# A change to a kernel

A Trainium2 kernel in raw Bass. Each change is traced through the code before it is run; then its result is given, and at the end why.

## The inputs

From the reference program:

~~~python
D_MODEL = 1024
BATCH = 1
SEQ = 512
DEPTH = 2
HEAD_DIM = 64
N_HEADS = 16
D_MIX = N_HEADS * HEAD_DIM
N_HEADS_A = 8
N_KV_A = 2
WINDOW = 128
N_HEADS_B = 4
MOBA_BLOCK = 256
MOBA_TOPK = 3
N_HEADS_C = 4
C_KV_LATENT = 128
N_IDX_HEADS = 4
IDX_DIM = 64
DSA_TOPK = 256
D_FF = 2816
N_BUCKETS = 32
MAX_DISTANCE = 128
RMS_EPS = 1e-6
Q_BLOCK = 128
A_Q = N_HEADS_A * HEAD_DIM
A_KV = N_KV_A * HEAD_DIM
B_QKV = N_HEADS_B * HEAD_DIM
C_Q = N_HEADS_C * HEAD_DIM
C_QIDX = N_IDX_HEADS * IDX_DIM
COL_SIZES = (A_Q, A_KV, A_KV, B_QKV, B_QKV, B_QKV, C_Q, C_KV_LATENT, C_QIDX, IDX_DIM, N_IDX_HEADS)
D_IN = A_Q + 2 * A_KV + 3 * B_QKV + C_Q + C_KV_LATENT + C_QIDX + IDX_DIM + N_IDX_HEADS
GRID_W = 64
CTX_LEN = 256
A_HEADS = 8
A_KV_HEADS = 2
A_WINDOW = 128
A_BLOCK = 128
B_HEADS = 8
NA_ROWS = 8
NA_COLS = 16
QA_W = A_HEADS * HEAD_DIM
KVA_W = A_KV_HEADS * HEAD_DIM
QKVB_W = B_HEADS * HEAD_DIM
EVEN_IN = QA_W + 2 * KVA_W + 3 * QKVB_W
EVEN_OUT = (A_HEADS + B_HEADS) * HEAD_DIM
def setup_inputs(seed=0):
    out = dict(first_inputs(seed))
    for name, value in second_inputs(seed + 1).items():
        if name != "x":
            out[name + "_2"] = value
    return out
def setup_inputs(seed=0):
    import zlib
    import numpy as np
    out = dict(_drawn_inputs(seed))
    spreads = {}
    factors = {'attn_sinks': 8.0,
     'kv_norm_c': 4.72,
     'norm_mix_2': 6.447,
     'a_q_norm_2': 8.0,
     'a_k_norm_2': 8.0,
     'a_sink_2': 8.0,
     'b_q_norm_2': 8.0,
     'b_k_norm_2': 8.0,
     'b_rpb_2': 8.0,
     'o_qa_norm_2': 8.0,
     'o_kva_norm_2': 6.425,
     'o_qn_nope_2': 8.0,
     'o_qn_rope_2': 8.0,
     'o_kn_nope_2': 8.0,
     'o_kn_rope_2': 8.0}
    for name, (base, spread) in spreads.items():
        noise = np.random.default_rng([zlib.crc32(name.encode()), seed]).standard_normal(out[name].shape)
        drawn = base * np.exp(spread * noise) if base else spread * noise
        out[name] = jnp.asarray(drawn.astype(out[name].dtype))
    for name, factor in factors.items():
        out[name] = (out[name] * factor).astype(out[name].dtype)
    return out
~~~

## The kernel

This version passes the check below. Parts that the changes do not touch are left out, as marked.

~~~python
from contextlib import ExitStack
import numpy as np
import concourse.bass as bass
from concourse import mybir
F32 = mybir.dt.float32
F32R = mybir.dt.float32r
ACT = mybir.ActivationFunctionType
ALU = mybir.AluOpType
AX = mybir.AxisListType.X
D = 1024
KC = D // 128
T = 512
CT = 256
# ... lines 14 to 33 left out
def program(nc, io):
# ... lines 35 to 41 left out
    with top:
        ps = top.enter_context(nc.psum_tensor("ps", [128, 8, 512], F32))
# ... lines 44 to 86 left out
        class Stream:
# ... lines 88 to 95 left out
            def load(self, sp, base=0, between=None):
                R = self.n_raw
                rounds, rest = divmod(self.total, R)
                def fetch(r, n):
# ... lines 100 to 102 left out
                    sp.dma_start(self.raw[:, r, :], src).then_inc(self.landed[r], 16)
# ... lines 104 to 115 left out
            def split_hi(self, act, n, i=0, step=0):
# ... lines 117 to 120 left out
                if n >= H:
                    act.wait_ge(self.used, n - H + 1 + i * step)
                act.activation(self.hi[:, n % H, :], self.raw[:, n % R, :], ACT.Copy).then_inc(self.hi_done, 1)
            def split_lo(self, dve, n, i=0, step=0):
                if n >= self.total:
                    return
                dve.wait_ge(self.hi_done, n + 1 + i * step)
                dve.tensor_tensor(self.lo[:, n % self.n_hl, :], self.raw[:, n % self.n_raw, :],
                                  self.hi[:, n % self.n_hl, :].bitcast(F32), ALU.subtract
                                  ).then_inc(self.lo_done, 1)
# ... lines 131 to 145 left out
        class Norm:
# ... lines 147 to 153 left out
            def scalar(self, act, src_ready=None):
                sq, root, h = self.tmp["sq"], self.tmp["root"], self.tmp["h"]
                for c in range(self.nk):
# ... lines 157 to 160 left out
                    act.activation(sq[:, c % 2, 0:self.n], self.src(c), ACT.Square).then_inc(self.sq_done, 1)
                act.wait_ge(self.sum_done, self.nk)
                act.activation(root[:, 0:self.n], self.acc(), ACT.Ln, bias=eps[:, 0:1],
                               scale=1.0 / (128 * self.nk)).then_inc(self.root_done, 1)
# ... lines 165 to 175 left out
            def tensor(self, pe):
                for c in range(self.nk):
                    pe.wait_ge(self.sq_done, c + 1)
                    pe.matmul(self.acc(), ones[:, :], self.tmp["sq"][:, c % 2, 0:self.n], start=(c == 0),
                              stop=(c == self.nk - 1)).then_inc(self.sum_done, 1)
            def vector(self, dve):
                inv, h = self.tmp["inv"], self.tmp["h"]
                def scale(c):
                    dve.scalar_tensor_tensor(out=h[:, c % 3, 0:self.n], in0=self.src(c), scalar=self.gain(c),
                                             in1=inv[:, 0:self.n], op0=ALU.mult, op1=ALU.mult
                                             ).then_inc(self.scaled, 1)
# ... lines 187 to 204 left out
        class Lift:
# ... lines 206 to 211 left out
            def split(self, act, c, x_ready=None):
# ... lines 213 to 218 left out
                act.activation(self.tmp["sq"][:, c % 2, :], self.x[:, c, :], ACT.Square).then_inc(self.sq_done, 1)
            def rest(self, dve, c):
# ... lines 221 to 224 left out
                if c >= 1:
                    dve.wait_ge(self.sq_done, c + 1)
# ... lines 227 to 235 left out
            def inverse_root(self, act):
# ... lines 237 to 240 left out
                act.activation(self.inv, self.tmp["root"], ACT.Exp, scale=-0.5).then_inc(self.inv_done, 1)
        class Squares:
# ... lines 243 to 245 left out
            def split(self, act, c, x_ready):
# ... lines 247 to 251 left out
                m.then_inc(self.sq_done, 1)
            def rest(self, dve, c):
                if c == 0:
                    return
                dve.wait_ge(self.sq_done, c + 1)
# ... lines 257 to 269 left out
        class FinalSquares:
# ... lines 271 to 273 left out
            def split(self, act, c, x_ready):
# ... lines 275 to 277 left out
                act.activation(self.tmp["sq"][:, c % 2, :], X[:, c, :], ACT.Square).then_inc(self.sq_done, 1)
            def rest(self, dve, c):
                dve.wait_ge(self.sq_done, c + 1)
# ... lines 281 to 293 left out
        class Scales:
# ... lines 295 to 299 left out
            def roots(self, act, which=None):
                which = range(len(self.parts)) if which is None else which
                for p in which:
                    part = self.parts[p]
                    act.activation(part["root"], part["sum"], ACT.Ln, bias=part.get("bias", eps[:, 0:1]),
                                   scale=1.0 / (128 * part["nk"])).then_inc(self.root_done, 1)
                for p in which:
                    part = self.parts[p]
                    act.wait_ge(self.root_done, p + 1)
                    act.activation(part["inv"], part["root"], ACT.Exp, scale=-0.5).then_inc(self.inv_done, 1)
            def held(self, m):
                return self.ring[m % len(self.ring)][:, 0:self.parts[self.steps[m][0]]["n"]]
            def high(self, act, m):
# ... lines 313 to 315 left out
                if part["shift"] is None:
                    act.activation(part["h"](0, c), self.held(m), ACT.Copy).then_inc(self.hi_done, 1)
# ... lines 318 to 320 left out
            def scale(self, dve, m):
                p, c = self.steps[m]
                part = self.parts[p]
                if c == 0:
                    dve.wait_ge(self.inv_done, p + 1)
                if m >= len(self.ring):
                    dve.wait_ge(self.lo_done, m - len(self.ring) + 1)
                dve.scalar_tensor_tensor(out=self.held(m), in0=part["src"](c), scalar=part["gain"](c), in1=part["inv"],
                                         op0=ALU.mult, op1=ALU.mult).then_inc(self.scaled, 1)
# ... lines 330 to 353 left out
            def ready(self, pe, p, c):
                pe.wait_ge(self.lo_done, sum(part["nk"] for part in self.parts[:p]) + c + 1)
        def two_tiles(pe, st, n, streams, bank, h_ready):
            st.ready(pe, n + 1)
            for s, stream in enumerate(streams):
                hh, hl = stream["h"]
                for kk in range(KC):
                    h_ready(pe, s, kk)
                    for k in range(2):
                        m = mm3(pe, ps[:, bank(k, s), 0:stream["n"]], st.at(n + k, kk * 128, kk * 128 + 128),
                                (hh[:, kk, :], hl[:, kk, :]), kk == 0, kk == KC - 1)
                        if s == len(streams) - 1 and kk == KC - 1:
                            m.then_inc(st.used, 1)
        class Mlp:
# ... lines 368 to 409 left out
            def tensor(self, pe, h_ready):
                st = self.st
                def first_pair():
# ... lines 413 to 415 left out
                    for kk in range(KC):
                        pe.wait_ge(self.lift.lo_done, kk + 1)
                        for k in range(2):
                            m = mm3(pe, ps[:, self.up_bank(0, k), :], st.at(self.up_tile(0, k), kk * 128, kk * 128 + 128),
                                    (hh[:, kk, :], hl[:, kk, :]), kk == 0, kk == KC - 1)
                            if kk == KC - 1:
                                m.then_inc(st.used, 1)
                    self.lift.sums(pe)
                def up(c, i, u):
# ... lines 425 to 429 left out
                    for k in range(2 if c == 0 else 0, self.up):
# ... lines 431 to 441 left out
                        m.then_inc(st.used, 1)
                def down(c, i, u):
# ... lines 444 to 447 left out
                    for g in range(2):
                        n = self.down_tile(c, g)
                        st.ready(pe, n, i, step)
                        for q in range(4):
# ... lines 452 to 461 left out
                            m.then_inc(self.down_done if q < 3 else st.used, 1)
# ... lines 463 to 467 left out
            def scalar(self, act):
# ... lines 469 to 484 left out
                def up(c, i, u):
                    step = u * self.per
                    for j in range(self.up):
                        n = self.up_tile(c, j)
                        st.split_hi(act, n + st.n_hl, i, step)
                        act.wait_ge(st.used, n + 1 + i * step)
# ... lines 491 to 512 left out
            def vector(self, dve):
# ... lines 514 to 521 left out
                def gated(c, i, u):
# ... lines 523 to 526 left out
                    for k in range(self.up):
# ... lines 528 to 530 left out
                        if k % 2 == 0:
                            dve.wait_ge(st.used, n + 1 + i * step)
# ... lines 533 to 538 left out
                        if k % 2:
                            dve.wait_ge(st.used, n + 1 + i * step)
# ... lines 541 to 562 left out
                def down(c, i, u):
                    step = u * self.per
                    for g in range(2):
                        n = self.down_tile(c, g)
                        for q in range(4):
                            if q < 3:
                                dve.wait_ge(self.down_done, 3 * (2 * c + g) + q + 1 + i * (6 * u))
                            else:
                                dve.wait_ge(st.used, n + 1 + i * step)
# ... lines 572 to 584 left out
                        st.split_lo(dve, n + st.n_hl, i, step)
# ... lines 586 to 588 left out
        class Project:
# ... lines 590 to 592 left out
            def tensor(self, pe, o_ready):
                o_ready(pe)
                for g in range(2):
                    for p in range(4):
# ... lines 597 to 609 left out
                        m.then_inc(self.st.used, 1)
            def bank(self, g, q, s):
                return q + 4 * (g if len(self.streams) == 1 else s)
            def scalar(self, act, tail=None):
                for n in range(8):
                    self.st.split_hi(act, self.n0 + n + self.st.n_hl)
# ... lines 616 to 620 left out
            def vector(self, dve, tail=None):
# ... lines 622 to 632 left out
                for n in range(8):
                    if n % 4 == 3:
# ... lines 635 to 639 left out
                        dve.wait_ge(self.st.used, self.n0 + n + 1)
                        update(n, 3)
                    self.st.split_lo(dve, self.n0 + n + self.st.n_hl)
# ... lines 643 to 649 left out
        class Attention:
            def __init__(self, S, tmp, units, groups, turns, q_wide=None, ahead=2, wide_by_act=True):
                self.wide_by_act = wide_by_act
                self.units, self.groups, self.turns, self.tmp, self.q_wide = units, groups, turns, tmp, q_wide
# ... lines 654 to 673 left out
                self.sinks_before = [sum(g["minus_sinks"] is not None for g in groups[:k]) for k in range(len(groups) + 1)]
# ... lines 675 to 695 left out
            def tensor(self, pe, ready):
# ... lines 697 to 710 left out
                def turn(g, p, bank, k):
                    pe.wait_ge(self.out_done, g + 1)
                    if k:
                        pe.wait_ge(self.chunk_lo, k - (bank != 6 + g % 2))
                    for j in range(4):
                        m = pe.transpose(ps[:, bank, 128 * j:128 * j + 128], self.turns[g][4 * p + j][0], ident[:, :])
                    m.then_inc(self.chunk_turned, 1)
# ... lines 718 to 745 left out
                for u in range(len(units) + 1):
# ... lines 747 to 751 left out
                    for step in self.turn_steps.get(u, ()):
                        turn(*step)
            def copy_pt(self, eng, copy, t, sem):
# ... lines 755 to 758 left out
                copy(self.tmp["pt"][:, u % 2, 128 * b:128 * (b + nb)], ps[:, 4 + t % 2, 0:128 * nb]).then_inc(sem, 1)
            def scalar(self, act, ready=None):
                tmp, units = self.tmp, self.units
                def exp(u):
# ... lines 763 to 768 left out
                    act.activation(self.row(u, 0, n), self.row(u, 0, n), ACT.Exp,
                                   bias=tmp["nm"][:, u % 16:u % 16 + 1], scale=-1.0,
                                   accum_out=tmp["sums"][:, u % 16:u % 16 + 1]).then_inc(self.exped, 1)
                    g = u // 8
                    if u % 8 == 7 and self.groups[g]["minus_sinks"] is not None:
                        act.wait_ge(self.arg_done, self.sinks_before[g] + 1)
                        act.activation(tmp["es"][:, :], tmp["arg"][:, :], ACT.Exp).then_inc(self.sink_done, 1)
                def widen(u):
# ... lines 777 to 781 left out
                    act.activation(self.q_wide[r, u % 4, :], units[u]["q"], ACT.Copy).then_inc(self.q_ready, 1)
# ... lines 783 to 789 left out
                for u in range(len(units) + 1):
                    for t in self.range_of(u) if u < len(units) else ():
                        if t % 2 == 0:
                            self.copy_pt(act, lambda o, i: act.activation(o, i, ACT.Copy), t, self.by_act)
                    widen(u + 4)
                    exp(u + self.ahead)
                    for g, p, bank, k in self.turn_steps.get(u, ()):
                        act.wait_ge(self.chunk_turned, k + 1)
                        for j in range(4):
                            m = act.activation(self.turns[g][4 * p + j][1], ps[:, bank, 128 * j:128 * j + 128], ACT.Copy)
# ... lines 800 to 811 left out
            def vector(self, dve, before_unit=None, ready=None):
                tmp, units = self.tmp, self.units
                def bias(u):
# ... lines 815 to 835 left out
                    if u % 8 == 7 and self.groups[g]["minus_sinks"] is not None:
# ... lines 837 to 840 left out
                        dve.tensor_tensor(tmp["arg"][:, :], tmp["nm"][:, r:r + 8], self.groups[g]["minus_sinks"],
                                          ALU.subtract).then_inc(self.arg_done, 1)
                def normalise(g):
# ... lines 844 to 846 left out
                    if self.groups[g]["minus_sinks"] is not None:
# ... lines 848 to 854 left out
                    if self.groups[g]["free_after"] is not None:
                        dve.wait_ge(self.chunk_turned, self.groups[g]["free_after"])
                    out, shape = self.groups[g]["out"], self.groups[g]["shape"]
# ... lines 858 to 867 left out
                for u in range(len(units) + 1):
# ... lines 869 to 874 left out
                    for g, p, bank, k in (*(self.turn_steps.get(u - 1, ())),
                                          *(self.turn_steps.get(u, ()) if u == len(units) else ())):
# ... lines 877 to 888 left out
        class FinalNorm:
            SUM, ROOT, OUT, FREE = 9, 10, 11, 13
            def __init__(self, S, tmp, bank):
                self.sq, self.acc, self.root, self.inv = tmp
                self.bank = bank
                self.sq_done, self.acc_done, self.sum_done = S("x_sq"), S("x_acc"), S("x_sum")
# ... lines 895 to 899 left out
            def scalar(self, act, i):
                if i == self.ROOT:
                    act.wait_ge(self.sum_done, 1)
                    act.activation(self.root, ps[:, self.bank, :], ACT.Ln, bias=eps[:, 0:1], scale=1.0 / D
                                   ).then_inc(self.root_done, 1)
                    act.wait_ge(self.root_done, 1)
                    act.activation(self.inv, self.root, ACT.Exp, scale=-0.5).then_inc(self.inv_done, 1)
                if i == self.FREE:
                    act.wait_ge(self.out_done, KC)
            def vector(self, dve, i):
                if 1 <= i <= KC:
# ... lines 911 to 914 left out
                    dve.tensor_tensor(dst, X[:, c, :], X[:, c, :], ALU.mult).then_inc(self.sq_done, 1)
                    if c:
                        dve.wait_ge(self.sq_done, c + 1)
# ... lines 918 to 923 left out
        class HeadTiles:
            def __init__(self, S, work, st, items, rot=None, cos=None, sin=None, beside=None):
                self.items, self.st, self.w, self.rot, self.cos, self.sin = items, st, work, rot, cos, sin
                self.beside = beside
                self.projected, self.sq_done, self.raw_done, self.sum_done = S("proj"), S("hsq"), S("raw"), S("hsum")
# ... lines 929 to 931 left out
                self.parts = [sum(not x["tiles"] for x in items[:k]) for k in range(len(items) + 1)]
# ... lines 933 to 938 left out
            def tensor(self, pe):
                items, w = self.items, self.w
                for i in range(len(items) + 2):
                    if i < len(items):
                        if i >= 2:
                            pe.wait_ge(self.raw_done, i - 1)
                        items[i]["project"](pe, i, self.st.used if items[i]["tiles"] else self.projected)
                    if 1 <= i <= len(items) and not items[i - 1]["plain"]:
                        k, it = i - 1, items[i - 1]
                        pe.wait_ge(self.sq_done, self.norms[k] + 1)
# ... lines 949 to 962 left out
            def scalar(self, act):
                items, w = self.items, self.w
                for i in range(len(items) + 1):
                    if i < len(items):
                        it = items[i]
                        for n in it["tiles"]:
                            self.st.split_hi(act, n + self.st.n_hl)
                        if it["tiles"]:
                            act.wait_ge(self.st.used, it["tiles"][-1] + 1)
                        else:
                            act.wait_ge(self.projected, self.parts[i] + 1)
                        if it["plain"]:
                            for dst, src, scale in it["copies"](i):
                                m = act.activation(dst, src, ACT.Copy, scale=scale)
                        else:
                            if self.norms[i] >= 2:
                                act.wait_ge(self.sum_done, self.norms[i] - 1)
                            act.activation(w["sq"][:, self.norms[i] % 2, 0:it["n"]], self.bank(i, 0, it["n"]), ACT.Square
                                           ).then_inc(self.sq_done, 1)
                            if self.norms[i] >= 2:
                                act.wait_ge(self.t_done, self.norms[i] - 1)
                            m = act.activation(w["raw"][:, self.norms[i] % 2, 0:it["n"]], self.bank(i, 0, it["n"]), ACT.Copy)
                        m.then_inc(self.raw_done, 1)
                    if i >= 1 and not items[i - 1]["plain"]:
# ... lines 987 to 990 left out
                        act.activation(w["root"][:, 0:it["n"]],
                                       ps[:, 4:6, :].rearrange("p a n -> p (a n)")[:, 0:it["n"]], ACT.Ln,
                                       bias=eps[:, 0:1], scale=it["scale"]).then_inc(self.root_done, 1)
# ... lines 994 to 996 left out
                        act.activation(w["inv"][:, 0:it["n"]], w["root"][:, 0:it["n"]], ACT.Exp, scale=-0.5
                                       ).then_inc(self.inv_done, 1)
                    self.beside.scalar(act, i)
            def vector(self, dve):
                items, w = self.items, self.w
                for i in range(len(items) + 2):
                    if i < len(items):
                        for n in items[i]["tiles"]:
                            self.st.split_lo(dve, n + self.st.n_hl)
                    if 1 <= i <= len(items) and not items[i - 1]["plain"]:
# ... lines 1007 to 1009 left out
                        dve.wait_ge(self.raw_done, k + 1)
                        if it["rope"]:
                            if k >= 1 and self.ropes[k - 1]:
                                dve.wait_ge(self.out_done, self.ropes[k - 1])
                            dve.scalar_tensor_tensor(out=w["t"][:, self.norms[k] % 2, 0:n], in0=w["raw"][:, self.norms[k] % 2, 0:n],
                                                     scalar=it["gain"], in1=w["inv"][:, 0:n], op0=ALU.mult,
                                                     op1=ALU.mult).then_inc(self.t_done, 1)
                        else:
                            for r, dst in it["dst"]:
                                m = dve.scalar_tensor_tensor(out=dst(0, n), in0=w["raw"][r, self.norms[k] % 2, 0:n],
# ... lines 1020 to 1040 left out
            def all_out(self, eng):
                eng.wait_ge(self.raw_done, len(self.items))
# ... lines 1043 to 1046 left out
        class HeadGroups:
            RAW, ROOT = 5, 6
            BLOCKS = 6
            def __init__(self, S, work, st, items, group, values, rot, cos, sin):
                self.items, self.st, self.w, self.values = items, st, work, values
                self.rot, self.cos, self.sin = rot, cos, sin
                self.projected, self.sq_done, self.raw_done, self.sum_done = S("proj"), S("hsq"), S("raw"), S("hsum")
# ... lines 1054 to 1056 left out
                L = len(items)
                self.groups = [range(a, min(a + group, L)) for a in range(0, L, group)]
                self.ends = {g[-1]: g for g in self.groups}
                self.parts = [sum(not x["frees"] for x in items[:k]) for k in range(L + 1)]
                self.ropes = [sum(x["rope"] for x in items[:k]) for k in range(L + 1)]
                self.turn_after, at = {}, 0
                for g in self.groups:
                    for k in g:
                        if items[k]["rope"]:
                            at = max(at, g[-1] + 2 + k - g[0])
                            self.turn_after.setdefault(at, []).append(k)
            def pair(self, i, a, b):
                return ps[:, 2 * (i % 2):2 * (i % 2) + 2, :].rearrange("p a n -> p (a n)")[:, a:b]
# ... lines 1070 to 1074 left out
            def tensor(self, pe):
                items, w, L = self.items, self.w, len(self.items)
                def sums(k):
                    pe.wait_ge(self.sq_done, k + 1)
# ... lines 1079 to 1084 left out
                def turn(k):
                    r = self.ropes[k]
                    pe.wait_ge(self.t_done, k + 1)
                    if r >= 2:
                        pe.wait_ge(self.sin_done, r - 1)
                    pe.matmul(ps[:, 6 + r % 2, 0:512], self.rot, w["raw"][k % self.RAW][:, 0:512],
                              start=True, stop=True).then_inc(self.rotated, 1)
                def value_block(j):
                    if j in (0, 2):
                        pe.wait_ge(self.raw_done, L - 1 + j // 2)
# ... lines 1095 to 1097 left out
                for i in range(max(L + 1, max(self.turn_after, default=0) + 1)):
                    if i < L:
                        if i >= 2:
                            pe.wait_ge(self.raw_done, i - 1)
                        items[i]["project"](pe, i, self.st.used if items[i]["frees"] else self.projected)
                    if 1 <= i <= L:
                        if i == L:
                            value_block(0).then_inc(self.v_mm, 1)
                            value_block(1).then_inc(self.v_mm, 1)
                        sums(i - 1)
                        if i == L:
                            for j in range(2, self.BLOCKS):
                                value_block(j).then_inc(self.v_mm if j < self.BLOCKS - 1 else self.st.used, 1)
                    for k in self.turn_after.get(i, ()):
                        turn(k)
            def scalar(self, act):
                items, w, L = self.items, self.w, len(self.items)
                def inverse_root(k):
                    act.wait_ge(self.root_done, k + 1)
                    root = w["root"][k % self.ROOT][:, 0:items[k]["n"]]
                    act.activation(root, root, ACT.Exp, scale=-0.5).then_inc(self.inv_done, 1)
                for i in range(L + 1):
                    if i < L:
                        it = items[i]
                        if it["frees"]:
                            act.wait_ge(self.st.used, it["frees"][-1] + 1)
                        else:
                            act.wait_ge(self.projected, self.parts[i] + 1)
                        if i >= 2:
# ... lines 1127 to 1136 stand in the diff
                        k, n = i - 1, items[i - 1]["n"]
                        act.wait_ge(self.sum_done, k + 1)
                        if k >= self.ROOT:
                            act.wait_ge(self.t_done, k - self.ROOT + 1)
                        act.activation(w["root"][k % self.ROOT][:, 0:n],
                                       ps[:, 4:6, :].rearrange("p a n -> p (a n)")[:, 0:n], ACT.Ln,
                                       bias=eps[:, 0:1], scale=items[k]["scale"]).then_inc(self.root_done, 1)
                        for e in self.ends.get(k, ()):
                            inverse_root(e)
                for j in range(self.BLOCKS):
                    if j < self.BLOCKS - 1:
                        act.wait_ge(self.v_mm, j + 1)
                    else:
                        act.wait_ge(self.st.used, self.values["tile"] + 1)
                    act.activation(self.values["dst"](j), ps[:, self.value_bank(j), :], ACT.Copy).then_inc(self.v_out, 1)
                self.st.split_hi(act, self.values["tile"] + self.st.n_hl)
            def vector(self, dve):
                items, w, L = self.items, self.w, len(self.items)
                def scale(k):
# ... lines 1156 to 1161 stand in the diff
                        return
                    for r, dst in it["dst"]:
                        m = dve.scalar_tensor_tensor(out=dst(0, n), in0=raw[r, 0:n], scalar=it["gain"][r, :],
                                                     in1=inv[r, 0:n], op0=ALU.mult, op1=ALU.mult)
                    m.then_inc(self.t_done, 1)
                def turn(k):
                    it, r, raw = items[k], self.ropes[k], w["raw"][k % self.RAW]
                    if it["rope"]:
                        if r:
                            dve.wait_ge(self.out_done, r)
                        dve.wait_ge(self.t_done, k + 1)
                        dve.tensor_tensor(w["cos"], raw[:, 0:512], self.cos, ALU.mult).then_inc(self.cos_done, 1)
                        dve.wait_ge(self.rotated, r + 1)
                        dve.tensor_tensor(w["sin"], ps[:, 6 + r % 2, 0:512], self.sin, ALU.mult).then_inc(self.sin_done, 1)
                        dve.wait_ge(self.cos_done, r + 1)
                        dve.wait_ge(self.sin_done, r + 1)
                        for rows, dst in it["dst"]:
                            m = dve.tensor_tensor(dst(0, 512), w["cos"][rows, :], w["sin"][rows, :], ALU.add)
# ... lines 1180 to 1198 stand in the diff
                eng.wait_ge(self.t_done, len(self.items))
                eng.wait_ge(self.out_done, self.ropes[-1])
            def item_out(self, eng, k):
                if self.items[k]["rope"]:
                    eng.wait_ge(self.out_done, self.ropes[k] + 1)
                else:
                    eng.wait_ge(self.t_done, k + 1)
        def setup():
            S = Sems()
            with ExitStack() as ctx:
                tab = sb(ctx, "bias_table", [33, 16])
                hot = sb(ctx, "bucket_lines", [33, 2, 640])
                line = sb(ctx, "line", [8, 2, 640])
                cond = sb(ctx, "cond", [2, D])
                cond_done = S("cond_done")
                loaded, small, line_done = S("loaded"), S("small"), S("line_done")
                line_mm, const = S("line_mm"), S("const")
                with nc.Block(no_gpsimd_drain=True) as block:
                    @block.sync
                    def _(sp):
                        for c in range(0, KC, 2):
                            sp.dma_start(X[:, c:c + 2, :], io["x"][:, c:c + 2, :]).then_inc(loaded, 16)
                        for dst, src in ((ones, "ones"), (vecs, "vecs"), (ident, "ident"), (head_ones, "head_ones")):
                            sp.dma_start(dst[:], io[src]).then_inc(loaded, 16)
                        sp.wait_ge(cond_done, 1)
                        sp.dma_start(silu_cond, cond[:]).then_inc(cond_out, 16)
                        sp.wait_ge(cond_out, 16)
                        sp.wait_ge(loaded, 16 * 8)
                    @block.scalar
                    def _(act):
# ... lines 1229 to 1279 left out
        def first_layers(ctx, shared, Hh, Hl, near, far, lv, upc, nsink, tri, QA, KD, VA, QB, KB, VB, QC, CKV, KCc, VC,
# ... lines 1281 to 1325 left out
            assert (n_mix + TRIO + 2) % st.n_hl == 0 and st.n_hl == 3
# ... lines 1327 to 1355 left out
            groups = [{"out": O[:, g % 2, :].rearrange("p (a b d) -> p a b d", a=1, d=64), "shape": (1, 8),
# ... lines 1357 to 1361 left out
            att = Attention(S, at, units, groups, turns, q_wide, 3, wide_by_act=False)
# ... lines 1363 to 1381 left out
            def conditioning_beside(half, layer):
                def sums(dve, c, k, i):
                    pair = (c - 1) // 2
                    slots = range(min(3, 24 - 5 * pair)) if c % 2 else range(3, min(5, 24 - 5 * pair))
                    made = 48 * half + 10 * pair
                    products = [(r, a) for r in slots for a in range(2)]
                    share = -(-len(products) // 4)
                    for r, a in products[share * k:share * k + share]:
                        if r == 0 and a == 0:
                            if c == 1 and isinstance(i, int):
                                dve.wait_ge(cond_in, layer * 32 + 16 * (half + 1))
                            if half or c > 1 or not isinstance(i, int):
                                dve.wait_ge(ada_kept, 5 * half + pair + i)
                        if a == 0:
                            each = 5 if r < 4 else 4
                            dve.wait_ge(ada_landed[r], layer * (32 * each) + 16 * (half * each + pair + 1) + i * 16)
# ... lines 1398 to 1402 left out
                    if c % 2 == 0 and k == 3:
                        n = min(10, 48 - 10 * pair)
                        dve.wait_ge(ada_summed, made + n + i * 10)
                        dve.tensor_copy(mod_flat[:, bass.ds(layer * 96 + 48 * half + 10 * pair + i * 10, n)],
                                        ada_sums[:, 0:n]).then_inc(ada_kept, 1)
                return sums
            with nc.Fori(0, DEPTH) as layer:
                mlp_a.beside, mlp_b.beside = conditioning_beside(0, layer), conditioning_beside(1, layer)
                with nc.Block() as block:
# ... lines 1412 to 1417 left out
                    def _(pool):
# ... lines 1419 to 1434 left out
                        def neighbourhood_biases():
                            raw, out = (flat[:, a:a + 1792].rearrange("p (b n) -> p b n", b=2) for a in (0, 2048))
                            mask = flat[:, 4096:4160]
                            def fetch(j):
                                pool.dma_start(raw[:, j % 2, :], io["near"][bass.ds(layer * 4 + j, 1)]
# ... lines 1440 to 1444 left out
                            for j in range(4):
# ... lines 1446 to 1448 left out
                                pool.tensor_tensor(out[:, j % 2, :].rearrange("p (v n) -> p v n", n=64),
                                                   mask.rearrange("p (v n) -> p v n", v=1).broadcast_to([128, 14, 64]),
                                                   raw[:, j % 2, :].rearrange("p (v n) -> p v n", n=64), ALU.subtract
# ... lines 1452 to 1479 left out
                    def _(pe):
# ... lines 1481 to 1509 left out
                        def value_trio():
                            st.ready(pe, n_mix + TRIO + 2)
                            hi, lo = st.hi, st.lo
                            for q in range(NQ):
# ... lines 1514 to 1522 left out
                                else:
                                    m.then_inc(st.used, 3)
                        def first_pair():
                            for j in range(2):
                                st.ready(pe, n_mix + j)
                            for k in range(KC):
                                pe.wait_ge(lifts[1].lo_done, k + 1)
                                for j in range(2):
                                    m = mm3(pe, ps[:, proj_bank(j), :], st.at(n_mix + j, 128 * k, 128 * k + 128),
                                            (Hh[:, k, :], Hl[:, k, :]), k == 0, k == KC - 1)
                                    if k == KC - 1:
                                        m.then_inc(st.used, 1)
                            lifts[1].sums(pe)
                        first_pair()
                        for j, (kind, dst) in enumerate(order):
# ... lines 1538 to 1552 left out
                            m.then_inc(st.used, 1)
# ... lines 1554 to 1572 left out
                    def _(act):
# ... lines 1574 to 1595 left out
                        for j, (kind, dst) in enumerate(order):
                            n = n_mix + j
                            if kind == "V":
                                if j == TRIO:
                                    for q in range(NQ):
                                        if q < NQ - 1:
                                            act.wait_ge(v_mm, q + 1)
                                        else:
                                            st.split_hi(act, n + st.n_hl)
                                            act.wait_ge(st.used, n + 3)
# ... lines 1606 to 1608 left out
                                        act.activation(VA[:, q, :], ps[:, q, 0:128], ACT.Identity, scale=own)
                                        act.activation(VB[:, q, :], ps[:, q, 128:384], ACT.Identity, scale=own
                                                       ).then_inc(evac_v, 1)
                                else:
                                    st.split_hi(act, n + st.n_hl)
                                continue
                            st.split_hi(act, n + st.n_hl)
                            if j == 1:
                                lifts[1].inverse_root(act)
                            if j == 3:
                                act.wait_ge(wi_mm, 1)
                                act.activation(WI[:, :, :], ps[:, 4, 0:16].rearrange("p (q n) -> p q n", n=4), ACT.Copy
                                               ).then_inc(wi_done, 1)
                                act.activation(inv_tok[:, :].rearrange("p (q n) -> p q n", n=1),
                                               ps[:, 4, 16:32].rearrange("p (q n) -> p q n", n=4)[:, :, 0:1], ACT.Copy
                                               ).then_inc(wi_done, 1)
                            if j == IDX_AFTER:
                                for i, (qb, _) in enumerate((q, i) for q in range(1, NQ) for i in range(4)):
# ... lines 1627 to 1630 left out
                                    act.activation(relu[:, i % 2, 0:nk], ps[:, 4 + i % 2, 0:nk], ACT.Relu, scale=1.0 / 16
# ... lines 1632 to 1636 left out
                            if j == CKV_AFTER + 1:
                                act.wait_ge(ckv_sum, 1)
                                act.activation(relu[:, 1, :], ps[:, 6, :], ACT.Ln, bias=eps[:, 0:1], scale=1.0 / 128
                                               ).then_inc(ckv_root, 1)
                                act.wait_ge(ckv_root, 1)
                                act.activation(relu[:, 0, :], relu[:, 1, :], ACT.Exp, scale=-0.5).then_inc(ckv_inv, 1)
                            if j == CKV_AFTER + 3:
                                act.wait_ge(kv_mm, 2)
                                act.activation(KCc[:, :], ps[:, 7, :], ACT.Copy).then_inc(kv_out, 1)
                                act.activation(VC[:, :, :], ps[:, 6, 0:256].rearrange("p (q n) -> p q n", n=64), ACT.Copy
# ... lines 1647 to 1652 left out
                    def _(dve):
                        dve.wait_ge(vecs_in, 16)
                        for c in range(KC):
                            lifts[0].rest(dve, c)
                            if c == 1:
                                st.split_lo(dve, 0)
                                st.split_lo(dve, 1)
                            if c == 5:
                                st.split_lo(dve, 2)
# ... lines 1662 to 1666 left out
                        for j, (kind, dst) in enumerate(order):
                            if kind != "V":
                                dve.wait_ge(st.used, n_mix + j + 1)
                                for d, a, e, scale in dst:
                                    m = dve.scalar_tensor_tensor(out=d, in0=ps[a:e, proj_bank(j), :], scalar=scale,
# ... lines 1672 to 1675 left out
                            st.split_lo(dve, n_mix + j + st.n_hl)
# ... lines 1677 to 1724 left out
        def scaled_parts(streams, layer, half, roots):
            parts = []
            for s, (stream, (root, inv)) in enumerate(zip(streams, roots)):
                gain, shift = modulation(layer, half, s)
                parts.append({"n": stream["n"], "nk": KC, "sum": ps[:, 6 + s, 0:stream["n"]], "root": root, "inv": inv,
                              "src": lambda c, x=stream["x"]: x[:, c, :], "gain": gain, "shift": shift,
                              "h": lambda part, c, h=stream["h"]: h[part][:, c, :]})
            return parts
        def gate(layer, half):
            return lambda s, o: mod[:, layer, 24 * half + 16 + o, s:s + 1]
        def even_layer(CX):
            S = Sems()
            N2 = T + CT
            with ExitStack() as ctx:
# ... lines 1739 to 1763 left out
                parts = scaled_parts(xs, 0, 0, [(carve(0, [T]), carve(T, [T])), (carve(2 * T, [CT]), carve(2 * T + CT, [CT]))])
# ... lines 1765 to 1795 left out
                def token_pair(pe, i, done):
                    n = items[i]["tiles"][0]
                    st.ready(pe, n + 1)
                    pe.wait_ge(heads.raw_done, i)
# ... lines 1800 to 1811 left out
                            "scale": 1.0 / HD, "gain": gain, "rope": rope, "dst": dst, "tiles": [i]}
# ... lines 1813 to 1834 left out
                                  "tiles": [14 + 2 * c, 15 + 2 * c], "copies": copies})
# ... lines 1836 to 1871 left out
                groups = [{"out": O[:, g % 2, :].rearrange("p (a b d) -> p a b d", a=1, d=64), "shape": (1, 8),
# ... lines 1873 to 1884 left out
                with nc.Block() as block:
# ... lines 1886 to 1925 left out
                    def _(dve):
# ... lines 1927 to 1947 left out
                        for j, (key, scale) in enumerate((("a_q_norm", -0.125), ("a_k_norm", 1.0),
                                                          ("b_q_norm", -0.125), ("b_k_norm", 1.0))):
                            dve.tensor_scalar(gains[:, j:j + 1], vec(key, 1), scale, None, ALU.mult).then_inc(prepared, 1)
# ... lines 1951 to 1998 left out
        def odd_layer(CX):
            S = Sems()
            N2 = T + CT
            with ExitStack() as ctx:
# ... lines 2003 to 2028 left out
                O = carve(4 * N2, [2, 512])
# ... lines 2030 to 2059 left out
                def project_latents(pe):
                    two_tiles(pe, st, 0, xs[:1], lambda k, s: lat_bank(k), scales.ready)
                    for i in range(2, 5):
                        pe.wait_ge(lat_done, i - 1)
                        project_x(pe, i, lat_bank(i), xs[:latents[i][1]]).then_inc(st.used, 1)
# ... lines 2065 to 2075 left out
                def latent_out(act, i):
                    dst, ns = latents[i]
                    src = both(lat_bank(i))[:, 0:T if ns == 1 else N2]
                    act.wait_ge(st.used, i + 1)
# ... lines 2080 to 2083 left out
                    act.activation(dst, src, ACT.Copy).then_inc(lat_done, 1)
# ... lines 2085 to 2099 left out
                def q_tile(n, h):
                    def go(pe, i, done):
                        for k in range(3):
# ... lines 2103 to 2106 left out
                            if c == 896 and k < 2:
                                m.then_inc(st.used, 1)
# ... lines 2109 to 2121 left out
                for half in range(2):
# ... lines 2123 to 2131 left out
                                      "tiles": [first] if p == 3 else [], "frees": [first] if p == 3 else [],
                                      "dst": [(slice(64 * h, 64 * h + 64), lambda a, b, c=2 * p + h: K[0:64, c, a:b])
                                              for h in range(2)]})
                    for h in range(8):
                        ends = {2: first + 1, 5: first + 2, 7: first + 3}
                        items.append({"project": q_tile(first + 1, h), "n": T, "ones": mla_ones[:, :],
                                      "scale": 1.0, "gain": gq[:, 0:1], "rope": True,
                                      "tiles": [ends[h]] if h in ends else [], "frees": [first + 3] if h == 7 else [],
# ... lines 2140 to 2146 left out
                    groups = [{"out": O[:, g % 2, :].rearrange("p (a b d) -> p a b d", a=1, d=64), "shape": (1, 8),
# ... lines 2148 to 2380 left out
~~~

## The check

Each version is built for the chip and then run in the instruction-level simulator with its race detector on. The run must end, and the outputs must be finite and agree with the reference within bounds. A version can fail by a data race, a semaphore race, a deadlock, NaN or inf, wrong values, a read of memory that it has not written, or a refusal by the build. The simulator fills memory that was never written with NaN and refuses most reads of bytes that still belong to an earlier tile. The race detector takes semaphore waits and drains, with what follows from them, as order. Queue order serves between TensorE's matmuls and transposes, except in the row-tile case below; on another engine it does not order a compute instruction's write after an earlier compute instruction's read, whatever the distance. It also counts as data races, when nothing orders them, two engines on one PSUM bank and 32-partition quadrant, reads included; two matmuls from different row tiles of one tiling mode into one bank and quadrant; and two Pool instructions in which different Q7 cores both read or both write the same 16 partitions, the cores being counted from each operand's start partition. A wait on an engine's compute instruction covers its earlier compute instructions. Most reads of SBUF or PSUM bytes last written under another tensor's name are refused, padding included.

## Change 1, to the kernel above

~~~diff
--- before.py
+++ after.py
@@ -1127,10 +1127,6 @@
                             act.wait_ge(self.sum_done, i - 1)
                         act.activation(w["sq"][i % 2][:, 0:it["n"]], self.pair(i, 0, it["n"]), ACT.Square
                                        ).then_inc(self.sq_done, 1)
-                        if i >= self.RAW:
-                            self.item_out(act, i - self.RAW)
-                        act.activation(w["raw"][i % self.RAW][:, 0:it["n"]], self.pair(i, 0, it["n"]), ACT.Copy
-                                       ).then_inc(self.raw_done, 1)
                         for n in it["tiles"]:
                             self.st.split_hi(act, n + self.st.n_hl)
                     if i >= 1:
@@ -1156,6 +1152,7 @@
                     it, n = items[k], items[k]["n"]
                     raw, inv = w["raw"][k % self.RAW], w["root"][k % self.ROOT]
                     dve.wait_ge(self.inv_done, k + 1)
+                    dve.wait_ge(self.raw_done, k + 1)
                     if it["rope"]:
                         dve.scalar_tensor_tensor(out=raw[:, 0:n], in0=raw[:, 0:n], scalar=it["gain"], in1=inv[:, 0:n],
                                                  op0=ALU.mult, op1=ALU.mult).then_inc(self.t_done, 1)
@@ -1180,19 +1177,21 @@
                             if it["n"] > 512:
                                 m = dve.tensor_copy(dst(512, it["n"]), raw[rows, 512:it["n"]])
                         m.then_inc(self.out_done, 1)
-                for i in range(L):
-                    for n in items[i]["tiles"]:
-                        self.st.split_lo(dve, n + self.st.n_hl)
-                    for g in self.groups:
-                        if g[-1] + 1 == i:
-                            for k in g:
-                                scale(k)
-                            for k in g:
-                                turn(k)
-                for k in self.groups[-1]:
-                    scale(k)
-                for k in self.groups[-1]:
-                    turn(k)
+                def copy(i):
+                    it = items[i]
+                    dve.wait_ge(self.sq_done, i + 1)
+                    if i >= self.RAW:
+                        self.item_out(dve, i - self.RAW)
+                    dve.tensor_copy(w["raw"][i % self.RAW][:, 0:it["n"]], self.pair(i, 0, it["n"])).then_inc(self.raw_done, 1)
+                for i in range(max(L + 1, max(self.turn_after, default=0) + 1)):
+                    if i < L:
+                        copy(i)
+                        for n in items[i]["tiles"]:
+                            self.st.split_lo(dve, n + self.st.n_hl)
+                    for k in self.ends.get(i - 1, ()):
+                        scale(k)
+                    for k in self.turn_after.get(i, ()):
+                        turn(k)
                 self.st.split_lo(dve, self.values["tile"] + self.st.n_hl)
             def all_out(self, eng):
                 eng.wait_ge(self.v_out, self.BLOCKS)
~~~

### Trace

1. The diff, in order.
 - Hunk 1: Act in `HeadGroups.scalar` loses `item_out(act, i - self.RAW)` and the copy of `pair(i)` into `w["raw"][i % 5]` with its `raw_done` increment. Square and `split_hi` stay.
 - Hunk 2: `scale(k)` gains `dve.wait_ge(self.raw_done, k + 1)`.
 - Hunk 3: DVE gains `copy(i)`: wait `sq_done >= i+1`, `item_out` for i >= 5, `tensor_copy`, `raw_done` increment. The loop now runs `copy(i)`, `split_lo`, group `scale`, then `turn` from `turn_after`, over PE's trip range.

2. Operands. The source is PSUM banks 2*(i%2) and 2*(i%2)+1, and the destination is SBUF. The Trainium skill's PSUM page lets VectorE read PSUM at any element-aligned address. A width of 768 spans two banks, and Act read the same pattern. The tensor `w["raw"]` is already a DVE output in `scale`, so the destination is an established operand. No new buffer appears.

3. PSUM pair, first trips. Can DVE read the bank while Act squares it? Item 0: Act waits for the projection, squares banks 0-1 and increments `sq_done` to 1; `copy(0)` waits for 1. Item 1: banks 2-3, `copy(1)` waits for 2, while Act and PE may touch only the other pair. Item 2: PE does `pe.wait_ge(self.raw_done, i - 1)`, value 1, before writing banks 0-1. That value comes from the completion of `copy(0)`, which itself follows Square(0). Square(2) waits for that projection. Both readers are therefore ordered before the next writer.

4. PSUM pair, last trips. `value_block(0)` waits for `raw_done >= L-1` and `value_block(2)` for L. All L copies are issued by DVE iteration L-1, before its tail turns. The counts retain their meaning, with one DVE increment per item. Lines 1095 to 1097 are left out and unaltered.

5. Raw slots. Does `copy(5)` overwrite slot 0 while item 0 is still read? `item_out(dve, 0)` waits for `out_done >= ropes[0]+1` if item 0 has rope, else `t_done >= 1`. For a rope item, the output waits for `cos_done` and `sin_done`, and the sine product waited for `rotated`. Both DVE's reads of raw and PE's rotation read are thus finished; the tail copy for `n > 512` carries the `out_done` increment. For a plain item, the last `scalar_tensor_tensor` carries `t_done`, and its completion covers the preceding partition slice. The write is ordered.

6. Read after write on DVE: `copy(k)` and then `scale(k)` in place. The new wait `raw_done >= k+1` closes it, as the skill's VectorE page says same-engine program order does not make such a read safe. `scale` also needs `inv_done >= k+1`. PE's `turn` waits for `t_done >= k+1`, so it reads the scaled data.

7. Removed Act waits. What else did `item_out(act, ...)` guard? Act writes `sq[i%2]`, guarded by `sum_done >= i-1`. It writes `root[k%6]`, guarded for k >= 6 by `t_done >= k-5`; at k=6 that is 1, item 0 scaled. The in-place `inverse_root` waits for `root_done`. `split_hi` has its own `used` wait. None relies on the removed wait.

8. Aliasing at entry. Could DVE write raw before an earlier user of those bytes has finished? The carve lines are left out. However, `copy(0)` waits on Square(0), and a wait on it covers Act's earlier instructions and their waits. The new copy inherits the order that the old Act copy had at entry. Later writers had to wait for the DVE and PE raw reads already, through `t_done` or `out_done`; `all_out` demands both.

9. Semaphore counts. `raw_done` moves wholly from Act to DVE. `sq_done` still has only Act as incrementer, `t_done` and `out_done` only DVE. Items are scaled and turned in order, so no threshold can be met by the wrong producer.

10. Does DVE wait on its own later work? `copy(k+5)` at iteration k+5 needs `turn(k)` issued by iteration k+4. `turn_after` places it at `g[-1] + 2 + k - g[0]`, which is k + 1 + size for a full group, subject to the running maximum. Size 3 gives k+4: item 0 turns at 4 and `copy(5)` follows at 5. For the next group, item 3, if it has rope, would turn at 7, and `copy(8)` follows. Size 4 would give k+5, behind the copy needing it, and would hang. In the old order this wait stood on Act, so it did not hold DVE ahead of its own turn.

11. The group argument is on a line left out. `RAW, ROOT = 5, 6` is compatible with size 3: ROOT holds two groups and RAW meets the k+4 distance. This supports the safe case without proving it. Plain items are scaled at `g[-1]+1`, at most k+3 with size 3, so their outputs precede `copy(k+5)`.

12. Cross-engine cycle with size 3, middle trip i=7. PE's `project(7)` needs `raw_done >= 6`, and `copy(5)` was issued at DVE iteration 5. `copy(5)` needs output 0, turned at iteration 4. PE issues `turn(0)` at its iteration 4, after `project(4)` and `sums(3)`, needing `raw_done >= 3`, `sq_done >= 4` and `t_done >= 1`. At 7, DVE does `copy(7)`, then `split_lo`, then `scale(6..8)` only at 9, and, if item 3 has rope, `turn(3)` here. PE's `turn(3)`, if there is one, would follow `project(7)` and `sums(6)`. Act's Square(7) needs `sum_done >= 6`, available from `sums(5)`. No cycle.

13. Weight stream. Act issues Square(i) before `split_hi`, and DVE issues `copy(i)` before `split_lo`; both come before DVE blocks in a turn. Thus PE's next tile cannot be held behind that turn. The final `split_lo` still follows all turns, while Act reaches its matching `split_hi` after the value copies.

14. Tail with L=12 and size 3, as an example. DVE iteration 12 scales 9..11, after Act's Ln(11) and the group's exponentials. Turns 9, 10 and 11 fall at 13, 14 and 15. The shared range reaches 15, so no output is lost. At 12, PE issues value blocks 0 and 1, then `sums(11)`, then the others; Act reaches the value copies without waiting for the DVE turns.

15. Weighing. Races, counts, slots and bank reads close. The riskiest access is `copy(i)` overwriting `w["raw"][i % 5]`, closed by `self.item_out(dve, i - self.RAW)`. The remaining danger is that same wait hanging if the hidden group size is 4. The printed constants fit 3, so the forecast is a pass with a hang as the alternative.

Verdict before the run: it passes the check (chance of passing: 72 in 100).

### Result

The version passed the check. It also gave the right result on a Trainium2 chip.

## Why change 1 passed

A near version failed with a data race:

~~~text
PsumBankConflict: PSUM bank conflict (core 0): DVE READ(ps) and the earlier Activation READ(ps) both use PSUM bank 0, partitions 0-31, and nothing orders them: the earlier instruction is Activation instruction #1672 and engine DVE is only synchronized with Activation instructions through #1671.
Prior Instruction I-17995 : ACT Activation wait:S[w_used_321]>=6 out=[dt.float32@ctx_x_164_set:[[2048, 128], [1, 768]]] in=[dt.float32@ps_set:[[4096, 128], [1, 768]], 0, 1, 0] func=ActivationFunctionType.Square  update:S[hsq_351]++1
[cut]
~~~

From that version to this one:

~~~diff
--- before.py
+++ after.py
@@ -1180,8 +1180,5 @@
                 def copy(i):
                     it = items[i]
-                    if it["frees"]:
-                        dve.wait_ge(self.st.used, it["frees"][-1] + 1)
-                    else:
-                        dve.wait_ge(self.projected, self.parts[i] + 1)
+                    dve.wait_ge(self.sq_done, i + 1)
                     if i >= self.RAW:
                         self.item_out(dve, i - self.RAW)
~~~

The easiest place to break was the PSUM pair. The raw copy has moved from Act, where it followed the Square on the same engine, to DVE, which reads the same `self.pair(i, 0, it["n"])`. `dve.wait_ge(self.sq_done, i + 1)` keeps it right: `copy(i)` starts only after Square(i) has completed, and Square(i) itself waited for the projection. After that, PE's `pe.wait_ge(self.raw_done, i - 1)` holds `project(i)` until `copy(i-2)` is done, so the pair is not rewritten early.

The near version waited in `copy` for `self.st.used` or `self.projected`, the same events Act waits for before its Square. Both engines could then read the pair together. The message shows this: DVE READ and Activation READ of `ps`, bank 0, partitions 0-31, the earlier one being Square #1672 with wait `w_used_321>=6`, while DVE is synchronized only through #1671. `sq_done` is the increment on that Square (`hsq_351`). The DVE instruction is not named; it is likely the `tensor_copy`.

The deciding rule is that two engines may not use one bank and quadrant unordered, reads included. It is in the message, and the Trainium skill's PSUM page measures ScalarE-read with VectorE-read as a real collision.

The trace in hindsight. The forecast was right. Step 3 decided it: it asked whether DVE can read the bank while Act squares it and closed that with `sq_done`, the very line the near version lacked. Recounted for size 3: item 0 turns at 2+2 = 4, before `copy(5)`; item 3, if it has rope, would turn at 7, before `copy(8)`; for size 4, item 0 would turn at 5, after `copy(5)` in that trip. Steps 10 and 11 rested on the left-out group argument, and size 3 was inferred from `RAW, ROOT = 5, 6`; the pass settles that this run does not hang, but does not print the size. Step 8 rested on left-out carve lines, and the pass shows no race there. The twelve items in step 14 were only an example.

To carry over. When a second read of a PSUM bank moves from Act to DVE, check that it waits on the completion of Act's own read (here `sq_done`) and not just on the matmul that feeds both, since two reads of one bank and quadrant also collide.
